# A change to a kernel

A Trainium2 kernel in raw Bass. Each change is traced through the code before it is run; then its result is given, and at the end why.

## The inputs

From the reference program:

~~~python
D_MODEL = 1024
BATCH = 1
SEQ = 256
DEPTH = 2
DEC_BATCH = 8
DEC_SEQ = 8
PAST_LEN = 1024
PAGE_SIZE = 128
N_A_LAYERS = DEPTH // 2
N_B_LAYERS = DEPTH - N_A_LAYERS
H_A = 8
DK_A = D_MODEL // (2 * H_A)
DV_A = D_MODEL // H_A
QK_W = H_A * DK_A
V_W = H_A * DV_A
IN_A_W = 2 * QK_W + 2 * V_W + 2 * H_A
CHUNK = 64
H_B = 8
HD_B = D_MODEL // H_B
QB_W = H_B * HD_B
BLOCK = 256
TOPK = 3
Q_BLOCK = 64
D_FF = 4 * D_MODEL
ALPHA = (2.0 * DEPTH) ** 0.25
BETA = (8.0 * DEPTH) ** -0.25
LN_EPS = 1e-5
F32 = jnp.float32
kernel_name = "yoco_mlstm_moba_decoder_step"
_drawn_inputs = setup_inputs
def setup_inputs(seed: int = 0) -> dict:
    key = jax.random.key(seed)
    ks = jax.random.split(key, 20)
    nrm = jax.random.normal
    n_pages = PAST_LEN // PAGE_SIZE
    n_used = DEC_BATCH * n_pages
    n_pool = (5 * n_used + 3) // 4
    page_table = jax.random.permutation(ks[0], n_pool)[:n_used].reshape(DEC_BATCH, n_pages).astype(jnp.int32)
    x_prompt = nrm(ks[1], (BATCH, SEQ, D_MODEL), F32)
    x_sample = nrm(ks[2], (DEC_BATCH, DEC_SEQ, D_MODEL), F32)
    state_C = 0.5 * nrm(ks[3], (N_A_LAYERS, DEC_BATCH, H_A, DK_A, DV_A), F32)
    state_n = nrm(ks[4], (N_A_LAYERS, DEC_BATCH, H_A, DK_A), F32)
    state_m = nrm(ks[5], (N_A_LAYERS, DEC_BATCH, H_A), F32)
    cache_k = nrm(ks[6], (n_pool, PAGE_SIZE, H_B, HD_B), F32)
    cache_v = nrm(ks[7], (n_pool, PAGE_SIZE, H_B, HD_B), F32)
    in_scale = jnp.concatenate([jnp.ones((2 * QK_W,), F32), jnp.full((V_W,), BETA, F32),
                                jnp.ones((V_W + 2 * H_A,), F32)]) * (D_MODEL ** -0.5)
    w_in_a = nrm(ks[8], (N_A_LAYERS, D_MODEL, IN_A_W), F32) * in_scale
    b_gate_a = jnp.concatenate([0.1 * nrm(ks[9], (N_A_LAYERS, H_A), F32),
                                3.0 + jax.random.uniform(ks[10], (N_A_LAYERS, H_A), F32, 0.0, 3.0)], axis=-1)
    w_out_a = nrm(ks[11], (N_A_LAYERS, V_W, D_MODEL), F32) * (V_W ** -0.5 * BETA)
    w_q_b = nrm(ks[12], (N_B_LAYERS, D_MODEL, QB_W), F32) * (D_MODEL ** -0.5)
    w_out_b = nrm(ks[13], (N_B_LAYERS, QB_W, D_MODEL), F32) * (QB_W ** -0.5 * BETA)
    kv_scale = jnp.concatenate([jnp.ones((QB_W,), F32), jnp.full((QB_W,), BETA, F32)]) * (D_MODEL ** -0.5)
    w_kv = nrm(ks[14], (D_MODEL, 2 * QB_W), F32) * kv_scale
    w_up = nrm(ks[15], (DEPTH, D_MODEL, D_FF), F32) * (D_MODEL ** -0.5)
    w_down = nrm(ks[16], (DEPTH, D_FF, D_MODEL), F32) * (D_FF ** -0.5 * BETA)
    ln_g = 1.0 + 0.02 * nrm(ks[17], (DEPTH, 2, D_MODEL), F32)
    ln_b = 0.02 * nrm(ks[18], (DEPTH, 2, D_MODEL), F32)
    return {"x_prompt": x_prompt, "x_sample": x_sample, "state_C": state_C, "state_n": state_n,
            "state_m": state_m, "cache_k": cache_k, "cache_v": cache_v, "page_table": page_table,
            "w_in_a": w_in_a, "b_gate_a": b_gate_a, "w_out_a": w_out_a, "w_q_b": w_q_b,
            "w_out_b": w_out_b, "w_kv": w_kv, "w_up": w_up, "w_down": w_down,
            "ln_g": ln_g, "ln_b": ln_b}
def setup_inputs(seed=0):
    import zlib
    import numpy as np
    out = dict(_drawn_inputs(seed))
    spreads = {}
    factors = {}
    for name, (base, spread) in spreads.items():
        noise = np.random.default_rng([zlib.crc32(name.encode()), seed]).standard_normal(out[name].shape)
        drawn = base * np.exp(spread * noise) if base else spread * noise
        out[name] = jnp.asarray(drawn.astype(out[name].dtype))
    for name, factor in factors.items():
        out[name] = (out[name] * factor).astype(out[name].dtype)
    return out
~~~

## The kernel

This version passes the check below. Parts that the changes do not touch are left out, as marked.

~~~python
import numpy as np
import concourse.bass as bass
from concourse import mybir
from contextlib import ExitStack
F32 = mybir.dt.float32
F32R = mybir.dt.float32r
I32 = mybir.dt.int32
ALU = mybir.AluOpType
ACT = mybir.ActivationFunctionType
AX = mybir.AxisListType
DM = 1024
NC8 = DM // 128
TP, TS = 256, 64
T = TP + TS
NB, LS = 8, 8
H = 8
DK = 64
PAGES = 8
PG = 128
BIG = 1.0e30
# ... lines 21 to 23 left out
Q_QK, Q_V, Q_O, Q_WOA, Q_MLP0, Q_WK, Q_WV, Q_WQ, Q_WOB, Q_MLP1, N_QUADS = 0, 1, 2, 3, 4, 12, 13, 14, 15, 16, 24
UPS = [Q_MLP0 + 2 * g for g in range(4)] + [Q_MLP1 + 2 * g for g in range(4)]
ACT_QUADS = sorted([Q_QK, Q_V, Q_O, Q_WK, Q_WV, Q_WQ] + UPS)
NT = 8 * N_QUADS
RAW, SPL = 4, 4
SLOPES = [2.0 ** -(h + 1) for h in range(H)]
def constants():
    p = np.arange(128)
    ident = np.eye(128, dtype=np.float32)
    ones = np.ones((128, 128), np.float32)
# ... lines 34 to 41 left out
    start[TP::LS] = True
    rows = np.zeros((128, 2 * T), np.float32)
    rows[:, 0:T] = np.where(start, 0, 1)
    rows[:, T:] = np.where(start, -BIG, 0)
    sel = np.zeros((128, 12 * 128), np.float32)
    for h in range(H):
        sel[h, h * 128:(h + 1) * 128] = 1
        sel[h, (8 + h // 2) * 128 + 64 * (h % 2):(8 + h // 2) * 128 + 64 * (h % 2) + 64] = 1
    d = np.zeros((128, 384), np.float32)
# ... lines 51 to 70 stand in the diff
    shape[axis] = n
    return v.to_broadcast(shape)
class Own:
    def __init__(self, eng, sem):
        self.eng, self.sem, self.n, self.shift = eng, sem, 0, 0
    def __call__(self, ins):
        self.n += 1
        ins.then_inc(self.sem, 1)
        self.eng.wait_ge(self.sem, self.shift + self.n)
def evac(t):
    q = t // 8
    mine = q in ACT_QUADS
    before = sum(1 for x in range(q) if (x in ACT_QUADS) == mine)
    return (0 if mine else 1), 8 * before + t % 8 + 1
def build(nc, x_prompt, x_sample, state_C, state_n, state_m, cache_k, cache_v, page_table,
          w_in_a, b_gate_a, w_out_a, w_q_b, w_out_b, w_kv, w_up, w_down, ln_g, ln_b,
          c_base, c_mlstm, c_sel, c_attn,
          y_prompt, y_sample, p_C, p_n, p_m, p_k, p_v, s_C, s_n, s_m, s_k_d, s_v_d):
    ctx = ExitStack()
    with ctx:
        at = [nc.sbuf_base + (-nc.sbuf_base) % 64]
        top = nc.sbuf_usable_end
        def put(name, shape, dt=F32, where=at):
            size = 4 * int(np.prod(shape[1:]))
            t = nc.alloc_sbuf_tensor_at(name, shape, dt, offset=where[0])
# ... lines 96 to 101 stand in the diff
        X = put("x", [128, NC8, T])
        XH = put("x_hi", [128, NC8, T], F32R)
        XL = put("x_lo", [128, NC8, T], F32R)
        qk_at = [at[0]]
        HH = put("h_hi", [128, NC8, T], F32R)
        HL = put("h_lo", [128, NC8, T], F32R)
        QA = put("q_attn", [128, H, T], F32, qk_at)
        KA = put("k_attn", [128, H, T], F32, qk_at)
        VT = put("v_tok", [128, 3, DM])
        FR = [put(f"fm{i}", [128, T]) for i in range(2)]
# ... lines 112 to 114 left out
        SQ = put("xx", [128, T])
        base = put("base", [128, 264])
        ident, ones, bmask = base[:, 0:128], base[:, 128:256], base[:, 256:264]
        lnT = put("ln_cols", [128, 64])
# ... lines 119 to 126 stand in the diff
        phase = at[0]
        a = [phase]
        C0 = put("C", [128, 4, NB, 128], F32, a)
        ewk = [a[0]]
# ... lines 131 to 135 left out
        WGL = put("wg_lo", [128, 8, 128], F32R, ewk)
# ... lines 137 to 155 left out
        m0 = small[:, 0:8]
        ael = small[:, 8:16]
        mnew = small[:, 16:25]
        atr = put("a_rows", [8, TS], F32, a)
# ... lines 160 to 166 stand in the diff
        PL = [put(f"p_logit{i}", [128, 384], F32, pr) for i in range(2)]
        PTt = [put(f"p_turned{i}", [128, 384], F32, pr) for i in range(2)]
        pst = put("p_stats", [128, 8 * 8], F32, pr)
        assert pr[0] <= b_[0]
        ln_at = [vreg]
        LT = [put(f"ln_t{i}", [128, 2, T], F32, ln_at) for i in range(2)]
        mu = put("ln_mu", [128, T], F32, ln_at)
        var = put("ln_var", [128, T], F32, ln_at)
# ... lines 175 to 193 stand in the diff
        s_raw = [sem(f"raw_loaded{i}") for i in range(RAW)]
        s_hi, s_lo, s_mm = sem("w_hi_split"), sem("w_lo_split"), sem("tile_done")
        s_ev = [sem("act_emptied"), sem("dve_emptied")]
        s_x, s_base, s_ml, s_gw, s_ln, s_n0, s_c0, s_at, s_tab = [
            sem(n) for n in ("x_in", "base_in", "mlstm_in", "gate_w_in", "ln_in", "n0_in", "c0_in", "attn_in", "table_in")]
        s_m0 = sem("m0_in")
        s_xt, s_xh, s_xl, s_xf = sem("x_turned"), sem("x_hi_done"), sem("x_lo_done"), sem("x_copied")
        s_lnt, s_lnc = sem("ln_turned"), sem("ln_copied")
        s_d, s_a, s_p = sem("dve_own"), sem("act_own"), sem("pool_own")
        s_gz, s_gh, s_gl, s_gp = sem("gate_zeroed"), sem("gate_hi"), sem("gate_lo"), sem("gate_done")
        s_gabs, s_gln, s_mt, s_emn, s_wsl, s_ws, s_al, s_aex = [
            sem(n) for n in ("gate_abs", "gate_log", "m_rows", "emn_rows", "ws_log", "ws_rows", "a_log", "a_rows_done")]
        s_colp, s_col = sem("cols_turned"), sem("cols_copied")
        s_bcp, s_bc = sem("pairs_cast"), sem("pairs_used")
        s_vt, s_vc = sem("v_turned"), sem("v_copied")
        s_sp, s_D, s_E, s_W = sem("mS_done"), sem("decay_log"), sem("decay_exp"), sem("weights_done")
        s_emp, s_emc, s_num, s_hg, s_hh, s_hl = [
            sem(n) for n in ("emn_cast", "emn_copied", "num_done", "gated", "h_hi_done", "h_lo_done")]
        s_kt, s_wk, s_km, s_cp, s_cadd, s_np, s_nadd = [
            sem(n) for n in ("k_tokens", "wsk_done", "wsk_masked_done", "c_product", "c_added", "n_product", "n_added")]
        s_cae = sem("c_decayed")
        s_sq = sem("relu_squared")
        s_st, s_lnp, s_var, s_rs, s_t, s_F, s_al2 = [
            sem(n) for n in ("sums_done", "stats_cast", "var_done", "rstd_guess", "centred", "ln_out", "x_scaled")]
        s_tp, s_tc, s_tv = sem("turn_done"), sem("turn_copied"), sem("v_turn_copied")
        s_to = [sem(f"turn_out{i}") for i in range(2)]
        s_pS, s_pmx, s_pex, s_pnm, s_pT, s_pTc, s_pV, s_pA = [
# ... lines 221 to 231 stand in the diff
        block = ctx.enter_context(nc.Block())
        def lhs_k(w):
            return w.rearrange("(k p) n -> p k n", p=128)
        win = w_in_a[0]
        def wsrc(u):
            q, j = u // 4, u % 4
            c = 256 * j
            w, c0 = {Q_QK: (win, 0), Q_V: (win, 1024), Q_O: (win, 2048), Q_WOA: (w_out_a[0], 0),
                     Q_WK: (w_kv, 0), Q_WV: (w_kv, 1024), Q_WQ: (w_q_b[0], 0), Q_WOB: (w_out_b[0], 0)}[q]
            return lhs_k(w[:, c0 + c:c0 + c + 256])
        @block.sync
        def _(sp):
            def load_unit(u, src, more=0):
                if isinstance(more, int) and u < RAW:
                    pass
                else:
                    sp.wait_ge(s_lo, 2 * (u - RAW) + 2 + 2 * more)
                sp.dma_start(raw[u % RAW][:, :, :], src).then_inc(s_raw[u % RAW], 16)
            sp.dma_start(base[:, :], c_base).then_inc(s_base, 16)
            sp.dma_start(VT[:, 0:2, :], x_prompt[0].rearrange("(t p) c -> p t c", p=128)).then_inc(s_x, 16)
            sp.dma_start(VT[0:64, 2, :], x_sample.rearrange("b t c -> (b t) c")).then_inc(s_x, 16)
            sp.dma_start(wgraw[:, :, :], lhs_k(win[:, 3072:3088])).then_inc(s_gw, 16)
# ... lines 254 to 262 left out
            sp.dma_start(lnN[0:32, :], ln_g.rearrange("l w (c p) -> (l w c) p", p=128)).then_inc(s_ln, 16)
            sp.dma_start(lnN[32:64, :], ln_b.rearrange("l w (c p) -> (l w c) p", p=128)).then_inc(s_ln, 16)
            sp.dma_start(n0[:, :], state_n[0].rearrange("b h k -> b (h k)")).then_inc(s_n0, 16)
            sp.dma_start(table[:, :], page_table.rearrange("b p -> (b p)").unsqueeze(0)).then_inc(s_tab, 16)
# ... lines 267 to 272 left out
            def mlp_loads(first, m):
                with sp.Fori(0, 4) as g:
                    for j in range(4):
                        load_unit(4 * first + j, lhs_k(w_up[m][:, bass.ds(g * 1024 + 256 * j, 256)]), 8 * g)
                    for j in range(4):
                        load_unit(4 * first + 4 + j,
                                  lhs_k(w_down[m][bass.ds(g * 1024, 1024), 256 * j:256 * j + 256]), 8 * g)
            mlp_loads(Q_MLP0, 0)
            for u in range(4 * Q_WK, 4 * Q_WK + 4):
                load_unit(u, wsrc(u))
# ... lines 283 to 304 stand in the diff
            mm = nc.tensor.matmul
            def dense(t, hi, lo, chunk_ready=None, turn=0, ev_shift=0, wait_ev=True):
                if wait_ev and t >= 2:
                    e, n = evac(t - 2)
                    pe.wait_ge(s_ev[e], n + ev_shift)
                pe.wait_ge(s_lo, t + 1 + 16 * turn)
                out = ps[t % 2][:, 0:T]
                for k in range(8):
# ... lines 313 to 316 left out
                    last = mm(out, WL[t % SPL][:, k, :], hi[:, k, :], start=False, stop=(k == 7))
                last.then_inc(s_mm, 1)
# ... lines 319 to 335 left out
            for k in range(8):
# ... lines 337 to 339 left out
                last = mm(ps[5][:, 0:T], WGL[:, k, :], XH[:, k, :], start=False, stop=(k == 7))
# ... lines 341 to 344 left out
            for j in range(4):
                last = nc.tensor.transpose(ps[7][:, 352 + 8 * j:360 + 8 * j], n0[:, 128 * j:128 * j + 128],
# ... lines 347 to 354 left out
            for j in range(4):
                s = sel[:, (8 + j) * 128:(9 + j) * 128]
                mm(ps[7][:, 64 + 64 * j:128 + 64 * j], s, atr[:, :], start=True, stop=True)
                last = mm(ps[7][:, 320 + 8 * j:328 + 8 * j], s, ael, start=True, stop=True)
# ... lines 359 to 404 left out
            def state_step(i):
# ... lines 406 to 420 left out
                if 4 <= i < 8:
                    j = i - 4
                    pe.wait_ge(s_km, j + 1)
                    for half in range(2):
# ... lines 425 to 427 left out
                        for bb in range(4):
                            b = 4 * half + bb
                            for h2 in range(2):
                                h = 2 * j + h2
                                last = mm(bank[64 * h2:64 * h2 + 64, 128 * bb:128 * bb + 128],
# ... lines 433 to 455 left out
            def kv_turn(i):
                n = i % 8
                if i < 8:
                    pe.wait_ge(s_ev[0], evac(8 * Q_WK + n)[1])
                    src = KA[:, n, :]
                else:
                    pe.wait_ge(s_ev[0], evac(8 * Q_WV + n)[1])
                    src = FR[n % 2]
# ... lines 464 to 479 left out
            def p_turn(h):
# ... lines 481 to 486 left out
                nc.tensor.transpose(ps[3][:, 256:384], pl[:, 256:384], ident).then_inc(s_pT, 1)
            def p_out(h):
                pe.wait_ge(s_pTc, h + 1)
                pe.wait_ge(s_tv, 8)
                if h >= 1:
                    pe.wait_ge(s_pA, h)
                c = slice(128 * h, 128 * h + 128)
                mm(ps[6][:, 0:256], VT[:, 0, c], PTt[h % 2][:, 0:256], start=True, stop=True)
                mm(ps[6][:, 128:256], VT[:, 1, c], PTt[h % 2][:, 256:384], start=False, stop=True,
                   skip_group_check=True).then_inc(s_pV, 1)
            def p_step(i):
                if 0 <= i - 2 < H:
                    p_out(i - 2)
                if 0 <= i - 1 < H:
                    p_turn(i - 1)
                if 0 <= i < H:
                    p_scores(i)
            for n in range(8):
                dense(8 * Q_WQ + n, XH, XL)
                if n == 0:
# ... lines 507 to 580 stand in the diff
            mlp(Q_MLP1, 32, 40)
            ln_stats(3)
            for n in range(8):
# ... lines 584 to 586 left out
                turn3(ps[4 + n % 2], X[:, n, :]).then_inc(s_tp, 1)
        @block.scalar
        def _(act):
# ... lines 590 to 599 left out
            def tile(t, turn=0):
                act.wait_ge(s_mm, t + 1 + 16 * turn)
                return ps[t % 2][:, 0:T]
# ... lines 603 to 690 left out
            def ln(l, last=False):
# ... lines 692 to 694 left out
                for n in range(8):
# ... lines 696 to 698 left out
                    src = LT[(n // 2) % 2][:, n % 2, :]
# ... lines 700 to 760 left out
            def p_exp(h):
# ... lines 762 to 764 left out
                A(pl[:, 128:384], pl[:, 128:384], ACT.Exp, bias=st[:, 1:2], accum_out=st[:, 3:4]).then_inc(s_pex, 1)
            def p_copy(h):
# ... lines 767 to 769 left out
                A(PTt[h % 2][:, :], ps[3][:, 0:384], ACT.Copy).then_inc(s_pTc, 1)
            def p_step(i):
                if 0 <= i - 2 < H:
                    act.wait_ge(s_pV, i - 2 + 1)
                    A(AT[:, i - 2, :], ps[6][:, 0:256], ACT.Copy).then_inc(s_pA, 1)
# ... lines 775 to 778 left out
            for n in range(8):
                t = 8 * Q_WQ + n
                A(QA[:, n, :], tile(t), ACT.Copy, scale=QSCALE).then_inc(s_ev[0], 1)
                split(t + 4)
                p_step(n - 1)
                if n == 3:
                    act.wait_ge(s_tv, 8)
                    store(p_v[0].rearrange("(t p) h d -> p t (h d)", p=128), VT[:, 0:2, :])
# ... lines 787 to 819 stand in the diff
            for n in range(8):
                split(8 * Q_WOB + n + 4)
            ln(2)
# ... lines 823 to 826 left out
            for n in range(8):
                i = 16 + n
                act.wait_ge(s_tp, i + 1)
                act.wait_ge(s_to[n % 2], 32 * 4 + 32 * (n // 2))
                A(KO[n % 2][:, 0:2, :], ps[4 + n % 2][:, 0:256].rearrange("p (t c) -> p t c", t=2), ACT.Copy)
                A(KO[n % 2][0:64, 2, :], ps[4 + n % 2][0:64, 256:384], ACT.Copy).then_inc(s_tc, 1)
                act.wait_ge(s_tc, 8 + n + 1)
                act.dma_start(y_prompt[0, :, 128 * n:128 * n + 128].rearrange("(t p) d -> p t d", p=128),
                              KO[n % 2][:, 0:2, :]).then_inc(s_to[n % 2], 16)
                act.dma_start(ys[:, 128 * n:128 * n + 128], KO[n % 2][0:64, 2, :]).then_inc(s_to[n % 2], 16)
            for i in range(2):
                act.wait_ge(s_to[i], 32 * 8)
            act.wait_ge(s_out, 16 * outs[0])
        @block.vector
        def _(dve):
# ... lines 842 to 961 left out
            def residual(t, turn=0, scale=None):
                n = t % 8
                dve.wait_ge(s_mm, t + 1 + 16 * turn)
                if scale is None:
                    ins = V.tensor_tensor(X[:, n, :], X[:, n, :], ps[t % 2][:, 0:T], ALU.add)
                else:
                    ins = V.scalar_tensor_tensor(X[:, n, :], X[:, n, :], scale, ps[t % 2][:, 0:T], ALU.mult, ALU.add)
# ... lines 969 to 1057 left out
            def p_max(h):
# ... lines 1059 to 1064 left out
                V.tensor_reduce(st[:, 1:2], pl[:, 128:384], AX.X, ALU.max, negate=True).then_inc(s_pmx, 1)
            def p_norm(h):
# ... lines 1067 to 1069 left out
                V.tensor_scalar(pl[:, 0:128], pl[:, 0:128], st[:, 4:5], None, ALU.mult).then_inc(s_pnm, 1)
                V.tensor_scalar(pl[:, 128:384], pl[:, 128:384], st[:, 5:6], None, ALU.mult).then_inc(s_pnm, 1)
            def p_step(i):
                if 0 <= i < H:
                    p_max(i)
                if 0 <= i < H:
                    p_norm(i)
            for n in range(8):
                split(8 * Q_WQ + n + 3)
                if n == 0:
# ... lines 1080 to 1145 stand in the diff
                V.tensor_tensor(XL[:, n, TP:T], AO[:, n, :], XH[:, n, TP:T].bitcast(F32), ALU.subtract)\
                    .then_inc(s_xl, 1)
            for n in range(8):
                residual(8 * Q_WOB + n)
                split(8 * Q_WOB + n + 3)
            ln(2)
            with dve.Fori(0, 3) as g:
# ... lines 1153 to 1156 left out
        def _(pool):
            G = nc.gpsimd
            own = Own(pool, s_p)
            def sums(l, q, n):
# ... lines 1161 to 1168 left out
                if n == 7:
                    G.tensor_copy(SQ[:, 0:1], A2[:, 0:1]).then_inc(s_st, 1)
            def scaled(l):
                for n in range(8):
                    pool.wait_ge(s_F, 8 * l + n + 1)
                    G.tensor_scalar(X[:, n, :], FR[n % 2][:, :], ALPHA, 1.0, ALU.mult, ALU.mult).then_inc(s_al2, 1)
            pool.wait_ge(s_num, H)
            for j in range(4):
                c = C0[:, j, :, :]
                G.tensor_tensor(c, c, bcast(aeP[:, j, :], 2, 128), ALU.mult).then_inc(s_cae, 1)
            def masked(j):
# ... lines 1180 to 1183 left out
                G.tensor_tensor(wsKm[:, :, :], bcast(wsK[0:64, 2, 128 * j:128 * j + 128], 1, NB),
                                bcast(bmask[0:64, :], 2, 128), ALU.mult).then_inc(s_km, 1)
            for n in range(8):
                sums(0, Q_WOA, n)
                if n >= 3 and n < 7:
                    masked(n - 3)
            scaled(0)
# ... lines 1191 to 1209 stand in the diff
            for n in range(8):
                sums(3, N_QUADS - 1, n)
INS = ["x_prompt", "x_sample", "state_C", "state_n", "state_m", "cache_k", "cache_v", "page_table", "w_in_a",
       "b_gate_a", "w_out_a", "w_q_b", "w_out_b", "w_kv", "w_up", "w_down", "ln_g", "ln_b"]
OUTS = [(1, TP, DM), (NB, LS, DM), (1, 1, H, DK, 128), (1, 1, H, DK), (1, 1, H), (1, TP, H, 128), (1, TP, H, 128),
        (1, NB, H, DK, 128), (1, NB, H, DK), (1, NB, H), (NB, LS, H, 128), (NB, LS, H, 128)]
# ... lines 1216 to 1225 left out
    for i, shape in enumerate(OUTS):
# ... lines 1227 to 1230 left out
~~~

## The check

Each version is built for the chip and then run in the instruction-level simulator with its race detector on. The run must end, and the outputs must be finite and agree with the reference within bounds. A version can fail by a data race, a semaphore race, a deadlock, NaN or inf, wrong values, a read of memory that it has not written, or a refusal by the build. The simulator fills memory that was never written with NaN and refuses most reads of bytes that still belong to an earlier tile.

## Change 1, to the kernel above

~~~diff
--- before.py
+++ after.py
@@ -51,20 +51,20 @@
     d[:, 0:128] = np.where(p[None, :] <= p[:, None], p[None, :] - p[:, None], -BIG)
     d[:, 128:384] = np.where(t[None, :] <= 128 + p[:, None], t[None, :] - 128 - p[:, None], -BIG)
     sl = np.array(SLOPES)
-    q = np.arange(LS)
-    dist = PAGES * PG + q[None, None, :] - (PG * np.arange(PAGES)[None, :, None] + p[:, None, None])
-    bs = -(sl[None, :, None, None] * dist[:, None]).reshape(128, 512).astype(np.float32)
-    bo = np.zeros((128, 512), np.float32)
+    key = np.tile(np.arange(PAGES * PG) - PAGES * PG, (128, 1)).astype(np.float32)
+    j, rb, rq = p // 32, p % 32 // 8, p % 8
     sb, sk = s // 8, s % 8
-    ok = (sb[:, None, None, None] == np.arange(NB)[None, None, :, None]) & (sk[:, None, None, None] <= q)
-    dd = -(sl[None, :, None, None] * (q[None, None, None, :] - sk[:, None, None, None]))
-    bo[0:64] = np.where(ok, dd, -BIG).reshape(64, 512)
-    n = np.tile(np.repeat(np.arange(4) + 1.0, LS), H)[None, :].repeat(128, 0).astype(np.float32)
+    slope = sl[4 * np.arange(2)[None, :] + j[:, None]]
+    g4 = 4 * np.arange(2)
+    ok = (sb[None, None, :] == rb[:, None, None] + g4[None, :, None]) & (sk[None, None, :] <= rq[:, None, None])
+    bo = np.where(ok[:, :, None, :], slope[:, None, :, None] * sk[None, None, None, :], -BIG)
+    bo = bo.reshape(128, 256).astype(np.float32)
+    n = np.tile(np.arange(4) + 1.0, (128, 2)).astype(np.float32)
     bm = np.zeros((128, 8), np.float32)
     bm[0:64] = (sb[:, None] == np.arange(NB)[None, :])
     base = np.concatenate([ident, ones, bm], 1)
     return {"c_base": base, "c_mlstm": np.concatenate([m, rows], 1), "c_sel": sel[0:8].copy(),
-            "c_attn": np.concatenate([d, bs, bo, n], 1)}
+            "c_attn": np.concatenate([d, key, bo, slope.astype(np.float32), n], 1)}
 def bcast(ap, axis, n):
     v = ap.unsqueeze(axis)
     shape = list(v.shape)
@@ -96,6 +96,7 @@
             where[0] += size + (-size) % 32
             assert where[0] <= top, (name, where[0], top)
             return t
+        raw2_at = at[0] + 2 * 8192
         raw = [put(f"raw{i}", [128, 8, 256]) for i in range(RAW)]
         WH = [put(f"w_hi{i}", [128, 8, 128], F32R) for i in range(SPL)]
         WL = [put(f"w_lo{i}", [128, 8, 128], F32R) for i in range(SPL)]
@@ -119,8 +120,9 @@
         bg = put("b_gate", [40, 1])
         table = put("page_table", [1, NB * PAGES], I32)
         phase_const = [at[0]]
-        cat = put("attn_tables", [128, 384 + 512 + 512 + 256])
-        dist, bias_past, bias_own, nidx = cat[:, 0:384], cat[:, 384:896], cat[0:64, 896:1408], cat[:, 1408:1664]
+        cat = put("attn_tables", [128, 384 + 1024 + 256 + 2 + 8])
+        dist, keys, bias_own = cat[:, 0:384], cat[:, 384:1408], cat[:, 1408:1664]
+        slope, nidx = cat[:, 1664:1666], cat[:, 1666:1674]
         cml = put("mlstm_tables", [128, 448 + 2 * T], F32, phase_const)
         n0 = put("n0", [8, H * DK], F32, phase_const)
         assert phase_const[0] <= at[0]
@@ -160,7 +162,10 @@
         aeP = put("ae_pairs", [128, 4, NB], F32, a)
         nout = put("n_out", [8, 512], F32, a)
         b_ = [phase]
-        Kp = [put(f"k_page{i}", [128, DM], F32, b_) for i in range(4)]
+        low = [phase]
+        b_[0] += 16384
+        raw_at = [raw2_at]
+        Kp = [put(f"k_page{i}", [128, DM], F32, raw_at) for i in range(4)]
         vreg = b_[0]
         Vp = [put(f"v_page{i}", [128, DM], F32, b_) for i in range(4)]
         pr = [vreg]
@@ -175,19 +180,23 @@
         rs = put("ln_rstd", [128, T], F32, ln_at)
         tmp = put("ln_tmp", [128, T], F32, ln_at)
         assert ln_at[0] <= b_[0]
-        KT = [put(f"k_turned{i}", [128, H, 128], F32, b_) for i in range(2)]
-        LO = put("own_logits", [64, 512], F32, b_)
-        SL = put("scores", [128, 512], F32, b_)
-        L = put("logits", [128, 512], F32, b_)
-        P = put("probs", [128, 512], F32, b_)
-        bsum = put("block_sums", [128, 256], F32, b_)[:, :]
-        eqs = put("excluded", [128, 256], F32, b_)[:, :]
-        s64 = put("small64", [128, 8 * 64], F32, b_)
-        Mx, mn, ix, Ps, rc, dg, PO, QB = [s64[:, 64 * i:64 * i + 64] for i in range(8)]
-        mcol = put("max_col", [64, 8], F32, b_)
+        b_[0] += 0
+        KT = [put(f"k_turned{i}", [128, H, 256], F32, low) for i in range(2)]
+        L = put("logits", [128, 2, PAGES * PG], F32, b_)
+        on_at = [b_[0] - 8192]
+        ON = put("o_rows", [128, 4, 2, 128], F32, on_at)
+        ko_at = [b_[0]]
+        PT = put("probs_turned", [128, 16, 128], F32, b_)
+        KO = [put(f"turned{i}", [128, 3, 128], F32, ko_at) for i in range(2)]
+        QZ = put("q_padded", [128, H, 4, 32], F32, b_)
+        PO = put("own_probs", [128, 2, 64], F32, b_)
+        PTo = put("own_turned", [64, 2, 128], F32, b_)
+        sm = put("soft_small", [128, 64], F32, b_)
+        bsum, mxb, pen, nb = sm[:, 0:8], sm[:, 8:16], sm[:, 16:24], sm[:, 24:32]
+        omx, mn, ix, m2, nbo = sm[:, 32:34], sm[:, 34:36], sm[:, 36:38], sm[:, 38:40], sm[:, 40:42]
+        acc, den, rden = sm[:, 42:52], sm[:, 52:54], sm[:, 54:56]
         AT = put("attn_prompt", [128, H, TP], F32, b_)
         AO = put("attn_sample", [128, H, TS], F32, b_)
-        KO = [put(f"turned{i}", [128, 3, 128], F32, b_) for i in range(2)]
         ps = [ctx.enter_context(nc.psum_tensor(f"ps{i}", [128, 512], F32)) for i in range(8)]
         def sem(name):
             return ctx.enter_context(nc.semaphore(name))
@@ -221,11 +230,13 @@
             sem(n) for n in ("pS_done", "p_max", "p_exp", "p_norm", "p_turn", "p_turn_copied", "p_out", "p_out_copied")]
         s_k = [sem(f"k_in{i}") for i in range(4)]
         s_v_ = [sem(f"v_in{i}") for i in range(4)]
-        s_own, s_lo_ = sem("own_scores"), sem("own_logits_done")
-        s_qb, s_ktr, s_kte, s_sc, s_sl, s_pg, s_mx, s_mtr, s_dg, s_mb, s_l3, s_pe, s_psum, s_den, s_pv, s_ao = [
-            sem(n) for n in ("q_batch", "k_turned_page", "k_copied_page", "page_scored", "scores_copied", "page_sums",
-                             "max_rows", "max_turned", "max_diag", "max_cast", "shifted", "exp_done", "prob_sums",
-                             "den_done", "page_summed", "attn_out")]
+        s_qz, s_ktr, s_sc, s_own, s_Lr, s_sm, s_ex, s_rd = [
+            sem(n) for n in ("q_padded_done", "k_turned_page", "pair_scored", "own_scored", "scores_read", "softmax_bias",
+                             "exp_done", "rden_done")]
+        s_qzz = sem("q_padded_zeroed")
+        s_kA, s_kD, s_ptt, s_ptc, s_pv, s_on, s_ot, s_ao = [
+            sem(n) for n in ("k_copied_act", "k_copied_dve", "probs_turned_n", "probs_copied", "page_summed",
+                             "o_scaled", "o_turned", "attn_out")]
         s_nm = sem("new_m")
         s_out = sem("stored")
         s_co, s_po = sem("c_stored"), sem("prompt_state_stored")
@@ -283,22 +294,37 @@
             sp.wait_ge(s_co, 16 * 8)
             sp.wait_ge(s_po, 16 * 4)
             sp.dma_start(cat[:, :], c_attn).then_inc(s_at, 16)
-            def load_k(b, p, freed=None):
-                page = sp.value_load(table[0:1, bass.ds(b * PAGES + p, 1)], min_val=0, max_val=cache_k.shape[0] - 1)
+            for u in range(4 * Q_WV, 4 * Q_WOB + 2):
+                load_unit(u, wsrc(u))
+            def load_page(cache, dst, loaded, index, freed=None):
+                page = sp.value_load(table[0:1, bass.ds(index, 1)] if not isinstance(index, int)
+                                     else table[0:1, index:index + 1], min_val=0, max_val=cache_k.shape[0] - 1)
                 if freed is not None:
-                    sp.wait_ge(s_ktr, freed)
-                sp.dma_start(Kp[p % 4][:, :], cache_k[bass.ds(page, 1)].rearrange("a t h d -> (a t) (h d)"))\
-                    .then_inc(s_k[p % 4], 16)
+                    sp.wait_ge(*freed)
+                sp.dma_start(dst[:, :], cache[bass.ds(page, 1)].rearrange("a t h d -> (a t) (h d)"))\
+                    .then_inc(loaded, 16)
+            def k_pages(first, last):
+                with sp.Fori(first // 4, last // 4) as i:
+                    for p in range(4):
+                        load_page(cache_k, Kp[p], s_k[p], 4 * i + p, (s_ktr, 4 * i + p - 3))
+            def v_pages(first, last):
+                with sp.Fori(first // 4, last // 4) as i:
+                    for p in range(4):
+                        load_page(cache_v, Vp[p], s_v_[p], 4 * i + p, (s_pv, 4 * i + p - 3))
             sp.wait_ge(s_tab, 16)
+            sp.wait_ge(s_lo, 8 * Q_WOB)
             for p in range(4):
-                load_k(0, p)
-            for u in range(4 * Q_WV, 4 * Q_WOB + 4):
+                load_page(cache_k, Kp[p], s_k[p], p)
+            sp.wait_ge(s_pA, H)
+            for p in range(4):
+                load_page(cache_v, Vp[p], s_v_[p], p)
+            k_pages(4, 36)
+            v_pages(4, 36)
+            k_pages(36, 64)
+            for u in range(4 * Q_WOB + 2, 4 * Q_WOB + 4):
+                sp.wait_ge(s_ktr, 64)
                 load_unit(u, wsrc(u))
-            for p in range(4, 8):
-                load_k(0, p, p - 4 + 1)
-            with sp.Fori(0, NB - 1) as i:
-                for p in range(8):
-                    load_k(i + 1, p, 8 * i + 8 + p - 4 + 1)
+            v_pages(36, 64)
             mlp_loads(Q_MLP1, 1)
         @block.tensor
         def _(pe):
@@ -507,74 +533,96 @@
                     kv_turn(15)
                 p_step(n - 1)
             pe.wait_ge(s_ev[0], evac(8 * Q_WQ + 7)[1])
-            for h in range(H):
-                last = mm(ps[7][0:64, 64 * h:64 * h + 64], KA[:, h, 256:320], QA[:, h, 256:320], start=True, stop=True)
-            last.then_inc(s_own, 1)
             for i in range(7, 10):
                 p_step(i)
             pe.wait_ge(s_pA, H)
-            def k_page(b, p, extra=None):
-                g = 8 * b + p
-                if p < 8:
-                    pe.wait_ge(s_k[p % 4], 16 * (2 * b + p // 4 + 1))
-                    if not (isinstance(b, int) and g < 2):
-                        pe.wait_ge(s_kte, 2 * (g - 2) + 2)
-                    for h in range(H):
-                        last = nc.tensor.transpose(ps[2 * (p % 2) + h // 4][:, 128 * (h % 4):128 * (h % 4) + 128],
-                                                   Kp[p % 4][:, 128 * h:128 * h + 128], ident)
-                    last.then_inc(s_ktr, 1)
-                if p >= 1:
-                    q = p - 1
-                    pe.wait_ge(s_kte, 2 * (g - 1) + 2)
-                    if q == 0:
-                        pe.wait_ge(s_qb, b + 1)
-                        if not isinstance(b, int):
-                            pe.wait_ge(s_sl, b)
-                    for h in range(H):
-                        last = mm(ps[4][:, 64 * h + 8 * q:64 * h + 8 * q + 8], KT[q % 2][:, h, :],
-                                  QB[:, 8 * h:8 * h + 8], start=True, stop=True)
-                    last.then_inc(s_sc, 1)
-            def page_sums(b):
-                pe.wait_ge(s_sl, b + 1)
-                mm(ps[5][:, :], ones, SL[:, :], start=True, stop=True).then_inc(s_pg, 1)
-            def max_turn(b):
-                pe.wait_ge(s_mx, b + 1)
-                nc.tensor.transpose(ps[6][:, 0:128], s64[:, 0:128], ident).then_inc(s_mtr, 1)
-            def max_cast(b):
-                pe.wait_ge(s_dg, b + 1)
-                mm(ps[6][:, 128:192], ones[0:64, :], dg[0:64, :], start=True, stop=True).then_inc(s_mb, 1)
-            def values(b):
-                pe.wait_ge(s_pe, 2 * b + 2)
-                O = ps[7]
+            def turn_page(P):
+                pe.wait_ge(s_k[P % 4], 16 * (P // 4 + 1))
+                if P >= 2:
+                    pe.wait_ge(s_kA, P - 1)
+                    pe.wait_ge(s_kD, P - 1)
                 for h in range(H):
-                    mm(O[:, 8 * h:8 * h + 8], VT[0:64, 2, 128 * h:128 * h + 128], PO[0:64, 8 * h:8 * h + 8],
-                       start=(h == 0), stop=True, skip_group_check=True)
-                pe.wait_ge(s_psum, b + 1)
-                mm(ps[6][:, 192:256], ones, Ps, start=True, stop=False)
-                mm(ps[6][:, 192:256], ones[0:64, :], PO[0:64, :], start=False, stop=True).then_inc(s_den, 1)
-                for p in range(8):
-                    pe.wait_ge(s_v_[p % 4], 16 * (2 * b + p // 4 + 1))
-                    for h in range(H):
-                        last = mm(O[:, 8 * h:8 * h + 8], Vp[p % 4][:, 128 * h:128 * h + 128],
-                                  P[:, 64 * h + 8 * p:64 * h + 8 * p + 8], start=False, stop=True,
+                    last = nc.tensor.transpose(ps[2 * (P % 2) + h // 4][:, 128 * (h % 4):128 * (h % 4) + 128],
+                                               Kp[P % 4][:, 128 * h:128 * h + 128], ident)
+                last.then_inc(s_ktr, 1)
+            def score_pair(pair):
+                G, bb, r = pair // 16, pair // 4 % 4, pair % 4
+                pe.wait_ge(s_kA, 2 * pair + 2)
+                pe.wait_ge(s_kD, 2 * pair + 2)
+                for a_ in range(2):
+                    for j in range(4):
+                        last = mm(ps[4 + 2 * a_ + r // 2][32 * j:32 * j + 32, 256 * (r % 2):256 * (r % 2) + 256],
+                                  QZ[:, 4 * a_ + j, bb, :], KT[pair % 2][:, 4 * a_ + j, :],
+                                  start=(bb == 0 and r % 2 == 0), stop=True, skip_group_check=True)
+                last.then_inc(s_sc, 1)
+            def probs_turn(G):
+                pe.wait_ge(s_kA, 32 * G + 32)
+                for a_ in range(2):
+                    for j in range(4):
+                        h = 4 * a_ + j
+                        last = mm(ps[0][32 * j:32 * j + 32, 64 * a_:64 * a_ + 64],
+                                  QA[:, h, TP + 32 * G:TP + 32 * G + 32], KA[:, h, TP:T], start=True, stop=True,
                                   skip_group_check=True)
-                    last.then_inc(s_pv, 1)
-            for p in range(9):
-                k_page(0, p)
-            with pe.Fori(0, NB - 1) as i:
-                for p in range(9):
-                    k_page(i + 1, p)
-                    if p == 0:
-                        page_sums(i)
-                    if p == 4:
-                        max_turn(i)
-                    if p == 6:
-                        max_cast(i)
-                values(i)
-            page_sums(NB - 1)
-            max_turn(NB - 1)
-            max_cast(NB - 1)
-            values(NB - 1)
+                last.then_inc(s_own, 1)
+                pe.wait_ge(s_ex, 10 * G + 2)
+                for a_ in range(2):
+                    last = nc.tensor.transpose(ps[1][0:64, 128 * a_:128 * a_ + 128], PO[:, a_, :], ident)
+                last.then_inc(s_ptt, 1)
+                for c in range(4):
+                    for i in range(4):
+                        m = 4 * c + i
+                        pe.wait_ge(s_ex, 10 * G + 2 + m // 2 + 1)
+                        if c >= 2 and i == 0:
+                            pe.wait_ge(s_ptc, 5 * G + c)
+                        last = nc.tensor.transpose(ps[4 + c % 2][:, 128 * i:128 * i + 128],
+                                                   L[:, m // 8, 128 * (m % 8):128 * (m % 8) + 128], ident)
+                    last.then_inc(s_ptt, 1)
+            def values(G):
+                def o(bb, a_, j):
+                    c = 256 * (bb % 2) + 128 * a_
+                    return ps[6 + bb // 2][32 * j:32 * j + 32, c:c + 128]
+                pe.wait_ge(s_ptc, 5 * G + 1)
+                for bb in range(4):
+                    for a_ in range(2):
+                        for j in range(4):
+                            h = 4 * a_ + j
+                            mm(o(bb, a_, j), PTo[:, a_, 32 * j:32 * j + 32], VT[0:64, 2, 128 * h:128 * h + 128],
+                               start=(bb % 2 == 0 and a_ == 0), stop=True, skip_group_check=True)
+                pe.wait_ge(s_ptc, 5 * G + 5)
+                for bb in range(4):
+                    for p in range(PAGES):
+                        P = 32 * G + 8 * bb + p
+                        pe.wait_ge(s_v_[P % 4], 16 * (P // 4 + 1))
+                        for a_ in range(2):
+                            for j in range(4):
+                                h = 4 * a_ + j
+                                last = mm(o(bb, a_, j), PT[:, 8 * a_ + p, 32 * j:32 * j + 32],
+                                          Vp[P % 4][:, 128 * h:128 * h + 128], start=False, stop=True,
+                                          skip_group_check=True)
+                        last.then_inc(s_pv, 1)
+            def out_turn(G):
+                pe.wait_ge(s_on, G + 1)
+                for bb in range(4):
+                    for a_ in range(2):
+                        last = nc.tensor.transpose(
+                            ps[6 + bb // 2][:, 256 * (bb % 2) + 128 * a_:256 * (bb % 2) + 128 * a_ + 128],
+                            ON[:, bb, a_, :], ident)
+                last.then_inc(s_ot, 1)
+            for G in range(2):
+                for pair in range(16 * G, 16 * G + 16):
+                    turn_page(2 * pair)
+                    turn_page(2 * pair + 1)
+                    if pair == 16:
+                        out_turn(0)
+                        pe.wait_ge(s_ao, 1)
+                    if pair % 16 == 1:
+                        pe.wait_ge(s_qz, G + 1)
+                    if pair % 16 >= 1:
+                        score_pair(pair - 1)
+                score_pair(16 * G + 15)
+                probs_turn(G)
+                values(G)
+            out_turn(1)
             for n in range(8):
                 dense(8 * Q_WOB + n, XH, XL, (lambda k: (s_xl, 24 + k + 1)) if n == 0 else None)
             ln_stats(2)
@@ -787,33 +835,48 @@
                     store(s_v_d.rearrange("b t h d -> (b t) (h d)"), VT[0:64, 2, :])
             for i in range(7, 10):
                 p_step(i)
-            def q_batch(b):
-                if not isinstance(b, int):
-                    act.wait_ge(s_sc, 8 * b)
-                A(QB.rearrange("p (h q) -> p h q", h=8), QA[:, :, bass.ds(TP + 8 * b, 8)], ACT.Copy).then_inc(s_qb, 1)
-            def k_copy(b, p):
-                g = 8 * b + p
-                act.wait_ge(s_ktr, g + 1)
-                if not (isinstance(b, int) and p < 2):
-                    act.wait_ge(s_sc, g - 1)
-                for half in range(2):
-                    A(KT[p % 2][:, 4 * half:4 * half + 4, :],
-                      ps[2 * (p % 2) + half][:, :].rearrange("p (h t) -> p h t", h=4), ACT.Copy).then_inc(s_kte, 1)
-            def probs(b):
-                act.wait_ge(s_l3, 2 * b + 2)
-                A(P[:, :], L[:, :], ACT.Exp).then_inc(s_pe, 1)
-                A(PO[0:64, :], PO[0:64, :], ACT.Exp).then_inc(s_pe, 1)
-            q_batch(0)
-            for p in range(8):
-                k_copy(0, p)
-            with act.Fori(0, NB - 1) as i:
-                for p in range(8):
-                    k_copy(i + 1, p)
-                    if p == 0:
-                        q_batch(i + 1)
-                probs(i)
-            probs(NB - 1)
-            act.wait_ge(s_ao, NB)
+            def q_lay(G):
+                if G == 0:
+                    act.wait_ge(s_qzz, 1)
+                else:
+                    act.wait_ge(s_sc, 16 * G)
+                for bb in range(4):
+                    ins = A(QZ[:, :, bb, 8 * bb:8 * bb + 8],
+                            QA[:, :, TP + 32 * G + 8 * bb:TP + 32 * G + 8 * bb + 8], ACT.Copy)
+                ins.then_inc(s_qz, 1)
+            def k_copy(P):
+                act.wait_ge(s_ktr, P + 1)
+                if P >= 4:
+                    act.wait_ge(s_sc, P // 2 - 1)
+                A(KT[P // 2 % 2][:, 0:4, 128 * (P % 2):128 * (P % 2) + 128],
+                  ps[2 * (P % 2)][:, :].rearrange("p (h t) -> p h t", h=4), ACT.Copy).then_inc(s_kA, 1)
+            def exps(G):
+                act.wait_ge(s_sm, G + 1)
+                for a_ in range(2):
+                    A(PO[:, a_, :], PO[:, a_, :], ACT.Exp, bias=nbo[:, a_:a_ + 1],
+                      accum_out=acc[:, 5 * a_ + 4:5 * a_ + 5]).then_inc(s_ex, 1)
+                for m in range(8):
+                    a_, n = m // 4, m % 4
+                    c = L[:, a_, 256 * n:256 * n + 256]
+                    A(c, c, ACT.Exp, bias=nb[:, m:m + 1], accum_out=acc[:, 5 * a_ + n:5 * a_ + n + 1])\
+                        .then_inc(s_ex, 1)
+            def out_copy(G):
+                act.wait_ge(s_ot, G + 1)
+                for bb in range(4):
+                    b = 4 * G + bb
+                    src = ps[6 + bb // 2][:, 256 * (bb % 2):256 * (bb % 2) + 256]\
+                        .rearrange("p (h r) -> p h r", h=8)[:, :, 8 * bb:8 * bb + 8]
+                    ins = A(AO[:, :, 8 * b:8 * b + 8], src, ACT.Copy)
+                ins.then_inc(s_ao, 1)
+            for G in range(2):
+                q_lay(G)
+                for P in range(32 * G, 32 * G + 32):
+                    k_copy(P)
+                    if P == 33:
+                        out_copy(0)
+                exps(G)
+            out_copy(1)
+            act.wait_ge(s_ao, 2)
             for n in range(8):
                 A(XH[:, n, 0:TP], AT[:, n, :], ACT.Copy)
                 A(XH[:, n, TP:T], AO[:, n, :], ACT.Copy).then_inc(s_xh, 1)
@@ -1080,66 +1143,63 @@
                     dve.wait_ge(s_tp, 16)
                     v_copy(7, s_tv, ps[5])
                 p_step(n - 1)
-            dve.wait_ge(s_own, 1)
-            V.tensor_tensor(LO[:, :], ps[7][0:64, :], bias_own, ALU.add).then_inc(s_lo_, 1)
             for i in range(7, 10):
                 p_step(i)
-            dve.wait_ge(s_lo_, 1)
-            LINKS = 11
-            def own_logits(b):
-                return LO[:, :].rearrange("p (h b q) -> p h b q", h=8, b=8)[:, :, bass.ds(b, 1), :]\
-                    if not isinstance(b, int) else LO[:, :].rearrange("p (h b q) -> p h b q", h=8, b=8)[:, :, b:b + 1, :]
-            def chain(b, own_at):
-                own.n, own.shift = own_at, (LINKS * b if not isinstance(b, int) else LINKS * b)
-                hnq = "p (h n q) -> p h n q"
-                v4 = lambda x: x.rearrange("p (h a q) -> p h a q", h=8, q=8)
-                h1q = lambda x: x.rearrange("p (h a q) -> p h a q", h=8, a=1)
-                dve.wait_ge(s_sc, 8 * b + 8)
-                V.tensor_copy(SL[:, :], ps[4][:, :]).then_inc(s_sl, 1)
-                dve.wait_ge(s_sl, b + 1)
-                V.tensor_tensor(L[:, :], SL[:, :], bias_past, ALU.add)
-                dve.wait_ge(s_pg, b + 1)
-                own(V.tensor_reduce(bsum.rearrange("p (m q) -> p m q", q=8),
-                                    ps[5][:, :].rearrange("p (m t q) -> p m q t", t=2, q=8), AX.X, ALU.add))
-                own(V.tensor_reduce(mn.rearrange("p (h q) -> p h q", h=8),
-                                    bsum.rearrange("p (h n q) -> p h q n", h=8, n=4), AX.X, ALU.min))
-                own(V.tensor_tensor(v4(eqs), v4(bsum), h1q(mn).to_broadcast([128, 8, 4, 8]), ALU.is_le))
-                own(V.tensor_tensor(eqs, eqs, nidx, ALU.mult))
-                own(V.tensor_reduce(ix.rearrange("p (h q) -> p h q", h=8),
-                                    eqs.rearrange("p (h n q) -> p h q n", h=8, n=4), AX.X, ALU.max))
-                own(V.tensor_tensor(v4(eqs), v4(nidx), h1q(ix).to_broadcast([128, 8, 4, 8]), ALU.is_equal))
-                for t in range(2):
-                    half = L[:, :].rearrange("p (m t q) -> p m t q", t=2, q=8)[:, :, t, :]
-                    ins = V.scalar_tensor_tensor(half, eqs.rearrange("p (m q) -> p m q", q=8), -BIG, half,
-                                                 ALU.mult, ALU.add)
-                own(ins)
-                own(V.tensor_reduce(Mx.rearrange("p (h q) -> p h q", h=8),
-                                    L[:, :].rearrange("p (h a q) -> p h q a", h=8, q=8), AX.X, ALU.max))
-                V.tensor_tensor(h1q(Mx[0:64, :]), h1q(Mx[0:64, :]), own_logits(b), ALU.max).then_inc(s_mx, 1)
-                dve.wait_ge(s_mtr, b + 1)
-                own(V.tensor_reduce(mcol[:, 0:1], ps[6][0:64, 0:128], AX.X, ALU.max))
-                V.tensor_scalar(dg[0:64, :], ident[0:64, 0:64], mcol[:, 0:1], None, ALU.mult).then_inc(s_dg, 1)
-                dve.wait_ge(s_mb, b + 1)
-                mb = ps[6][:, 128:192]
-                V.tensor_tensor(v4(L[:, :]), v4(L[:, :]), h1q(mb).to_broadcast([128, 8, 8, 8]), ALU.subtract)\
-                    .then_inc(s_l3, 1)
-                V.tensor_tensor(h1q(PO[0:64, :]), own_logits(b), h1q(mb[0:64, :]), ALU.subtract).then_inc(s_l3, 1)
-                dve.wait_ge(s_pe, 2 * b + 2)
-                V.tensor_reduce(Ps.rearrange("p (h q) -> p h q", h=8),
-                                P[:, :].rearrange("p (h a q) -> p h q a", h=8, q=8), AX.X, ALU.add).then_inc(s_psum, 1)
-                dve.wait_ge(s_den, b + 1)
-                own(V.reciprocal(rc, ps[6][:, 192:256]))
-                dve.wait_ge(s_pv, 8 * b + 8)
-                dst = AO[:, :, :].rearrange("p h (b q) -> p h b q", q=8)
-                dst = dst[:, :, b:b + 1, :] if isinstance(b, int) else dst[:, :, bass.ds(b, 1), :]
-                own(V.tensor_tensor(dst, h1q(ps[7][:, 0:64]), h1q(rc), ALU.mult))
-            before = own.n
-            with dve.Fori(0, NB - 1) as i:
-                chain(i, before)
-                assert own.n - before == LINKS, own.n - before
-            chain(NB - 1, before)
-            V.tensor_copy(mcol[:, 1:2], mcol[:, 0:1]).then_inc(s_ao, NB)
-            own.n, own.shift = before + LINKS * NB, 0
+            V.memset(QZ[:, :, :, :], 0.0).then_inc(s_qzz, 1)
+            def k_copy(P):
+                dve.wait_ge(s_ktr, P + 1)
+                if P >= 4:
+                    dve.wait_ge(s_sc, P // 2 - 1)
+                V.tensor_copy(KT[P // 2 % 2][:, 4:8, 128 * (P % 2):128 * (P % 2) + 128],
+                              ps[2 * (P % 2) + 1][:, :].rearrange("p (h t) -> p h t", h=4)).then_inc(s_kD, 1)
+            def softmax(G):
+                dve.wait_ge(s_sc, 16 * G + 16)
+                for c in range(4):
+                    V.tensor_reduce(bsum[:, 2 * c:2 * c + 2], ps[4 + c][:, :].rearrange("p (n k) -> p n k", n=2),
+                                    AX.X, ALU.add)
+                    V.scalar_tensor_tensor(L[:, c // 2, 512 * (c % 2):512 * (c % 2) + 512],
+                                           keys[:, 512 * (c % 2):512 * (c % 2) + 512], slope[:, c // 2:c // 2 + 1],
+                                           ps[4 + c][:, :], ALU.mult, ALU.add)
+                dve.wait_ge(s_own, G + 1)
+                own(V.tensor_tensor(PO[:, :, :].rearrange("p a k -> p (a k)"), ps[0][:, 0:128],
+                                    bias_own[:, 128 * G:128 * G + 128], ALU.add))
+                an_ = "p (a n) -> p a n"
+                V.tensor_reduce(mxb, L[:, :, :].rearrange("p a (n k) -> p (a n) k", n=4), AX.X, ALU.max)
+                V.tensor_reduce(omx, PO[:, :, :], AX.X, ALU.max)
+                own(V.tensor_reduce(mn, bsum.rearrange(an_, a=2), AX.X, ALU.min))
+                own(V.tensor_tensor(pen.rearrange(an_, a=2), bsum.rearrange(an_, a=2), bcast(mn, 2, 4), ALU.is_le))
+                own(V.tensor_tensor(pen, pen, nidx, ALU.mult))
+                own(V.tensor_reduce(ix, pen.rearrange(an_, a=2), AX.X, ALU.max))
+                own(V.tensor_tensor(pen.rearrange(an_, a=2), nidx.rearrange(an_, a=2), bcast(ix, 2, 4), ALU.is_equal))
+                own(V.tensor_scalar(pen, pen, -BIG, None, ALU.mult))
+                own(V.tensor_tensor(mxb, mxb, pen, ALU.add))
+                own(V.tensor_reduce(m2, mxb.rearrange(an_, a=2), AX.X, ALU.max))
+                own(V.tensor_tensor(m2, m2, omx, ALU.max))
+                V.tensor_scalar(nbo, m2, -1.0, None, ALU.mult)
+                V.tensor_tensor(nb.rearrange(an_, a=2), pen.rearrange(an_, a=2), bcast(m2, 2, 4), ALU.subtract)\
+                    .then_inc(s_sm, 1)
+                if G == 0:
+                    for i in range(2):
+                        dve.wait_ge(s_to[i], 32 * 4)
+                dve.wait_ge(s_ptt, 5 * G + 1)
+                V.tensor_copy(PTo[:, :, :], ps[1][0:64, 0:256].rearrange("p (a r) -> p a r", a=2)).then_inc(s_ptc, 1)
+                for c in range(4):
+                    dve.wait_ge(s_ptt, 5 * G + c + 2)
+                    V.tensor_copy(PT[:, 4 * c:4 * c + 4, :], ps[4 + c % 2][:, :].rearrange("p (m r) -> p m r", m=4))\
+                        .then_inc(s_ptc, 1)
+                own(V.tensor_reduce(den, acc.rearrange("p (a n) -> p a n", a=2), AX.X, ALU.add))
+                own(V.reciprocal(rden, den))
+                dve.wait_ge(s_pv, 32 * G + 32)
+                for c in range(4):
+                    bb, a_ = 2 * (c // 2), c % 2
+                    ins = V.tensor_scalar(ON[:, bb:bb + 2, a_, :],
+                                          ps[6 + c // 2][:, :].rearrange("p (b a d) -> p b a d", b=2, a=2)[:, :, a_, :],
+                                          rden[:, a_:a_ + 1], None, ALU.mult)
+                ins.then_inc(s_on, 1)
+            for G in range(2):
+                for P in range(32 * G, 32 * G + 32):
+                    k_copy(P)
+                softmax(G)
             for n in range(8):
                 dve.wait_ge(s_xh, 8 * 3 + n + 1)
                 V.tensor_tensor(XL[:, n, 0:TP], AT[:, n, :], XH[:, n, 0:TP].bitcast(F32), ALU.subtract)
@@ -1191,19 +1251,6 @@
             for n in range(8):
                 sums(1, Q_WK - 1, n)
             scaled(1)
-            pool.wait_ge(s_tab, 16)
-            pool.wait_ge(s_pA, H)
-            def load_v(b, p, freed=None):
-                page = pool.value_load(table[0:1, bass.ds(b * PAGES + p, 1)], min_val=0, max_val=cache_v.shape[0] - 1)
-                if freed is not None:
-                    pool.wait_ge(s_pv, freed)
-                pool.dma_start(Vp[p % 4][:, :], cache_v[bass.ds(page, 1)].rearrange("a t h d -> (a t) (h d)"))\
-                    .then_inc(s_v_[p % 4], 16)
-            for p in range(8):
-                load_v(0, p, p - 3 if p >= 4 else None)
-            with pool.Fori(0, NB - 1) as i:
-                for p in range(8):
-                    load_v(i + 1, p, 8 * i + 8 + p - 3)
             for n in range(8):
                 sums(2, Q_WOB, n)
             scaled(2)
~~~

### Trace

1. The diff in order.
- `constants`: past bias becomes `key` (1024 wide), `bo` shrinks to 256, `slope` (2) and `n` (8) are added; `c_attn` is 384+1024+256+2+8 = 1674 wide.
- Allocation: `raw2_at`; `cat` views; `Kp` over raw2 and raw3; `KT` at `phase`; `ON` over `L`; `KO` over `PT`; new `QZ`, `PO`, `PTo`, `sm`.
- Semaphores: the old chain is replaced by `s_qz`, `s_kA`, `s_kD`, `s_ptt`, `s_ptc`, `s_on` and others.
- sync: units first, then K and V pages in quarters, units 62 and 63 late.
- tensor: two groups of four requests, banks 0 to 7. scalar: `q_lay`, `k_copy`, `exps`, `out_copy`. vector: zero fill, half of the K copies, `softmax`. gpsimd: the V loads go.

2. Tables. `ok` is (128,2,64), `slope[:, None, :, None] * sk` is (128,1,2,64), so `bo` is (128,2,2,64), 256 columns. Rows are 32j+8bb+q with head 4a+j, which `j, rb, rq` match. Past logits get slope·(key−1024) and own ones slope·sk; both omit the same per-row −slope·q, which softmax cancels. `cat` is 6696 bytes against 6656 before and overlays `cml` plus `n0` (6400), so the assert holds.

3. Space. Offsets from `phase`: V pages 16384 to 32768, `L` to 40960, `PT` to 49152, `QZ` to 53248, `PO` 53760, `PTo` 54784, `sm` 55040, `AT` 63232, `AO` 65280. The old list ended at 66592, so it shrinks. Two `KT` of 8192 fill exactly the 16384 set aside.

4. Do K pages strike a raw unit still in use? Raw tiles are 8192 bytes, so `raw2_at` begins raw2, and four pages of 4096 cover raw2 and raw3. These last hold units 58 and 59, tiles 116 to 119. `sp.wait_ge(s_lo, 8 * Q_WOB)` is 120, past all of them. The vector engine reaches tile 119 at `split(8 * Q_WQ + n + 3)`, n=4. The scalar engine runs ahead to tile 123 in that phase, needing units 60 and 61; these are in raw0 and raw1 and load before the wait. Units 62 and 63 wait for `s_ktr` 64, when every K page is read. Tile 124 is split only after the attention. This closes.

5. Page loads. Page P waits `s_ktr` or `s_pv` at P−3, the end of page P−4 in its slot. K 4..35 need turns up to 32; V 4..35 need `s_pv` up to 32, all from `values(0)`; K 36 needs turn 33, which uses page 32, already loaded. V 36 needs 33, the first page of `values(1)`. The single sync queue therefore never waits on something behind it. `Vp` overlays the prompt tiles, and `sp.wait_ge(s_pA, H)` covers that.

6. K turns. Page P uses banks 2(P%2) and +1 after both copies of P−2 (`s_kA`, `s_kD` at P−1). `KT[P // 2 % 2]` is rewritten after `s_sc` P//2−1, the end of pair P//2−2. At P=4 that is 1, at P=33 it is 15, at P=63 it is 30. Each bank has one reader engine.

7. Scores and the PSUM bits. `start=(bb == 0 and r % 2 == 0)`: for each bank and each quadrant j the first matmul clears; r odd finds clear bits and overwrites columns 256:512; bb 1..3 add. The Trainium skill's PSUM page gives clearing per bank and written quadrant, so four column tiles do not disturb each other. Nonzero columns of `QZ` for bb are 8bb..8bb+7, the rest zero from the memset, so adding leaves other rows alone. `q_lay(0)` waits `s_qzz`; `q_lay(1)` waits `s_sc` 16. Output partitions 0, 32, 64, 96 are the tile positions the TensorE page allows.

8. Softmax. Is `L` read before it lands? The writes carry no increment, but the `own` on `PO` follows them and the queue is strict FIFO, so its wait covers them. `bsum[:, 2*c:2*c+2]` is block 4a+n with c=2a+r//2. `mn`, `pen`, `ix`, `mxb`, `m2` each wait on the preceding `own`; `omx` and `mxb` end before later `own` waits. `nb` = pen − m2 carries the exclusion into the exponent. Each vector operation has at most one PSUM input.

9. Turned probabilities. `s_ex` rises 10 per group: 2 for `PO`, then 8. Chunk m waits 10G+2+m//2+1, the exp of its 256-wide block. Banks 4 and 5 are reused at c=2 after `s_ptc` 5G+2, the copy of c=0, and at c=3 after 5G+3. `ps[0]` for own scores follows `s_kA` 32; `ps[1]` follows the exp, which follows the vector engine's copies. `acc` is read after `s_ptt` 5G+5, itself after all ten exps.

10. Overlays. `PT` covers `KO`: the waits `s_to[i]` ≥ 128 match the later `32 * 4 + 32 * (n // 2)`, four K turns of two stores per buffer. `ON` covers `L`: it is written after `s_pv` 32, when every transpose of `L` is past. `L` is rewritten after `s_sc` 32, which PE issues after `out_turn(0)`. `KO` now lies at phase+40960 during K turning, where mLSTM tiles may have lain; those sizes and their store waits are left out, so this stays open.

11. Values. Own probabilities start each bank at bb even, a=0, per quadrant; the bank's other columns find clear bits. Past matmuls then accumulate all 32 rows, and only rows 8bb..8bb+7 are kept. Masked own entries are exp of about −1e30, zero, so no NaN. `ON` is scaled by `rden`, turned, and `src` with h=8, r=32 picks 128a+32j+8bb, which is head 4a+j.

12. Group boundary, the likeliest cycle. After `values(0)` PE turns pages 32 and 33, then waits `s_on` 1, which precedes the vector engine's `k_copy(32)`. The scalar engine runs `exps(0)`, `q_lay(1)`, `k_copy(32)`, `k_copy(33)`, `out_copy(0)`: it needs `s_ktr` 34 and `s_ot` 1, both issued before PE waits `s_ao` 1. Only then does `score_pair(16)` clear banks 6 and 7. No cycle. `turn_page(32)` rewrites banks 0 and 1 after `s_ptc` 5.

13. Tail. `s_ao` reaches 2 from `out_copy(1)`, and `act.wait_ge(s_ao, 2)` precedes the read of `AO`. Dense tile 120 reuses bank 0 after `s_ptc` 10. The vector engine's `own.shift` stays 0 and the Python count is now unrolled. Of the waits removed from gpsimd, the one on `s_pA` returns in sync, where the one on `s_tab` already stood.

14. Weighing. No printed line gives a fault. The riskiest new access is the K pages over raw2 and raw3, closed by `sp.wait_ge(s_lo, 8 * Q_WOB)` on entry and `sp.wait_ge(s_ktr, 64)` on exit. What remains is `KO`'s new place over hidden mLSTM tiles, a possible race only. The forecast is a pass.

Verdict before the run: it passes the check (chance of passing: 76 in 100).

### Result

The version passed the check.

## Why change 1 passed

A near version failed with a data race:

~~~text
RaceCondition: Single-core race (core 0)
WRITE(probs_turned_140) without proper synchronization with prior op READ(turned0_141) that updates turn_out0 to 128, but this WRITE only waited on turn_out0 >= 96. The prior op is SDMA packets on HWDGE queue of Activation (qActDynamicHW) engines 0,1,2,3,4,5,6,7,8,9,10,11,12,13,14,15 (#27 on engine 0).
Prior Instruction I-6640 : ACT DMACopy out=[dt.float32@out_10_dram_set+768:[[1024, 64], [1, 128]]] in=[dt.float32@turned0_141_set+256:[[384, 64], [1, 128]]] queue=qActDynamicHW mode=Copy oob_is_err=True cce_op=AluOpType.bypass single_packet=False ant_dge_precooked=False  update:S[turn_out0]+=16
[cut]
~~~

From that version to this one:

~~~diff
--- before.py
+++ after.py
@@ -1179,4 +1179,7 @@
                 V.tensor_tensor(nb.rearrange(an_, a=2), pen.rearrange(an_, a=2), bcast(m2, 2, 4), ALU.subtract)\
                     .then_inc(s_sm, 1)
+                if G == 0:
+                    for i in range(2):
+                        dve.wait_ge(s_to[i], 32 * 4)
                 dve.wait_ge(s_ptt, 5 * G + 1)
                 V.tensor_copy(PTo[:, :, :], ps[1][0:64, 0:256].rearrange("p (a r) -> p a r", a=2)).then_inc(s_ptc, 1)
~~~

The easiest place to break was `PT` over `KO`: both start at `ko_at`, `PT` holds 8192 bytes and the two `KO` buffers 3072. The key-turning stage leaves stores from `KO` in flight on the scalar queue, and no data dependency links them to the vector copies into `PT`. Each buffer serves four of the eight turns, with two stores of 16 each, so its counter reaches 4 × 32 = 128. The lines `for i in range(2):` and `dve.wait_ge(s_to[i], 32 * 4)` hold the vector engine until both counters are full, before `PTo` and then `PT` are written.

The near version lacks only those lines. Its message names a write of `probs_turned_140`, a read of `turned0_141` that takes `turn_out0` to 128, and a wait of only `>= 96`. The 96 is likely inherited from the scalar engine's wait before its fourth use of the buffer; that line is left out. `KO[1]` is not named, but chunks 0 and 1 of `PT`, 2048 bytes each, cover it too.

The deciding rule is the message's: a write needs proper synchronization with the last store that reads its bytes, here a wait for that store's count. The Trainium skill's DMA page agrees that only the full increment shows the data has landed.

On a chip. No chip run of this version is shown, and a pass in the simulator leaves that open.

The trace in hindsight. Step 10 decided it: it matched "≥ 128" to four turns of two stores per buffer. Step 14, however, ranks the K pages over raw2 and raw3 as the riskiest access; the near run broke at `PT` over `KO`.

Step 12 is false in "Only then does `score_pair(16)` clear banks 6 and 7": pair 16 clears banks 4 and 6, and bank 7 is first cleared by pair 18, later still, so the order holds. Step 1 is false in "K and V pages in quarters": each cache loads 4, then 32, then 28 pages. Step 1 is also false in "`n` (8) are added": `n` was in `c_attn` before, 256 wide, and shrinks to 8; only `slope` is new beside it.

The doubt in step 10 about `KO` over earlier mLSTM tiles rested on left-out lines; the pass settles it for the simulator only.

To carry over. When a buffer is laid over one that stores still read, count every increment those stores make on its semaphore, and check that the new writer is ordered, by its own wait or through another engine's, after the full count of each buffer covered.
